# A change to a kernel

A Trainium2 kernel in raw Bass. Each change is traced through the code before it is run; then its result is given, and at the end why.

## The inputs

From the reference program:

~~~python
D_MODEL = 1024
BATCH = 1
SEQ = 512
DEPTH = 1
DEC_BATCH = 8
DEC_SEQ = 4
PAST_LEN = 1024
PAGE_SIZE = 128
HEAD_DIM = 64
N_HEADS = 8
KV_HEADS = 2
HPG = N_HEADS // KV_HEADS
ATTN_WIDTH = N_HEADS * HEAD_DIM
KV_WIDTH = KV_HEADS * HEAD_DIM
ROT_DIM = HEAD_DIM // 4
ROT_HALF = ROT_DIM // 2
ROPE_THETA = 500000.0
CMP_BLOCK = 32
CMP_STRIDE = 16
CMP_HIDDEN = 128
SEL_BLOCK = 64
TOP_N = 16
N_INIT_BLOCKS = 1
N_LOCAL_BLOCKS = 2
WINDOW = 512
QBLK = 128
GMLP_GROUPS = 4
CHUNK = 128
GMLP_GROUP_WIDTH = 128
GMLP_WIDTH = GMLP_GROUPS * GMLP_GROUP_WIDTH
N_BRANCH = 2
IN_WIDTH = ATTN_WIDTH + 6 * KV_WIDTH + 3 * N_HEADS + ATTN_WIDTH + 3 * GMLP_WIDTH + N_BRANCH * D_MODEL
NEG = -1e30
BIG = 1e30
EPS = 1e-6
kernel_name = 'nsa_gmlp_gated_hybrid_step'
~~~

The reference program's inputs, by name, type and shape:

~~~text
x_prompt: float32 [1, 512, 1024]
x_sample: float32 [8, 4, 1024]
cache_k_cmp: float32 [1, 80, 128, 2, 64]
cache_v_cmp: float32 [1, 80, 128, 2, 64]
cache_k_sel: float32 [1, 80, 128, 2, 64]
cache_v_sel: float32 [1, 80, 128, 2, 64]
cache_k_win: float32 [1, 8, 512, 2, 64]
cache_v_win: float32 [1, 8, 512, 2, 64]
page_table: int32 [8, 8]
norm_g: float32 [1, 1024]
w_in: float32 [1, 1024, 5400]
cmp_k_w1: float32 [1, 2048, 128]
cmp_k_b1: float32 [1, 128]
cmp_k_w2: float32 [1, 128, 64]
cmp_k_b2: float32 [1, 64]
cmp_v_w1: float32 [1, 2048, 128]
cmp_v_b1: float32 [1, 128]
cmp_v_w2: float32 [1, 128, 64]
cmp_v_b2: float32 [1, 64]
v_norm_g: float32 [1, 512]
v_norm_b: float32 [1, 512]
w_spatial: float32 [1, 4, 128, 128]
b_spatial: float32 [1, 4, 128]
w_pa: float32 [1, 512, 1024]
w_pb: float32 [1, 512, 1024]
w_o: float32 [1, 1024, 1024]
final_g: float32 [1024]
~~~

## The kernel

This version passes the check below. Parts that the changes do not touch are left out, as marked.

~~~python
from contextlib import ExitStack
import numpy as np
import concourse.bass as bass
from concourse import mybir
F32 = mybir.dt.float32
F32R = mybir.dt.float32r
I32 = mybir.dt.int32
U32 = mybir.dt.uint32
ALU = mybir.AluOpType
ACT = mybir.ActivationFunctionType
AX = mybir.AxisListType.X
P = 128
D = 1024
KD = D // P
TP, NB, TQ = 512, 8, 4
TS = NB * TQ
T = TP + TS
NT = TP // P
HALF = T // 2
G, J, H, DH = 2, 4, 8, 64
PAST, PAGE = 1024, 128
NCS = (PAST + TQ - 32) // 16 + 1
NCP = (TP - 32) // 16 + 1
NSEL = PAST // 64 + 1
QB = 4
NQ = NB // QB
NEG = -1e30
EPS = 1e-6
SCALE = DH ** -0.5
ROT = 16
THETA = 500000.0
C_Q, C_KCMP, C_KSEL, C_KWIN, C_GL, C_ZA, C_U, C_V, C_ZB, C_R = 0, 512, 768, 1024, 1280, 1304, 1816, 2328, 2840, 3352
SW = 280
SLOTS = [("B0", "tm", C_KCMP, 256), ("B1", "tm", C_KSEL, 256), ("C0", "tm", C_KWIN, 280),
# ... lines 35 to 42 left out
SLOT = {s[0]: n for n, s in enumerate(SLOTS)}
NRAW = 3
FINS = [NT] + list(range(NT))
FIN_CUT = 512
CONSTS = {}
def _layout(items):
    at = 0
    for name, width in items:
        CONSTS[name] = (at, at + width)
        at += width
    return at
NC_CONST = _layout([("ident", 128), ("causal", 512), ("cos_tok", 5 * ROT), ("sin_tok", 5 * ROT), ("cos_blk", NCS),
# ... lines 55 to 57 left out
def constants():
    c = np.zeros((P, NC_CONST), np.float32)
    def put(name, a):
        a = np.asarray(a, np.float32)
        c[:a.shape[0], CONSTS[name][0]:CONSTS[name][0] + a.shape[1]] = a
    p = np.arange(P)
    put("ident", np.eye(P))
    causal = np.zeros((P, 512), np.float32)
    causal[:, 384:] = np.where(np.arange(P)[None] <= p[:, None], 0.0, NEG)
    put("causal", causal)
    inv = np.power(np.float32(THETA), -np.arange(0, ROT, 2, dtype=np.float32) / np.float32(ROT)).astype(np.float32)
    cos, sin = np.zeros((P, 5, ROT), np.float32), np.zeros((P, 5, ROT), np.float32)
    for i in range(5):
        pos = (i * P + p if i < NT else PAST + p % TQ).astype(np.float32)
        ang = pos[:, None] * inv[None]
        cos[:, i], sin[:, i] = np.tile(np.cos(ang), (1, 2)), np.tile(np.sin(ang), (1, 2))
    put("cos_tok", cos.reshape(P, -1))
    put("sin_tok", sin.reshape(P, -1))
    ang = (np.arange(NCS) * 16 + 31).astype(np.float32)[None] * inv[:, None]
    cb, sb = np.ones((DH, NCS), np.float32), np.zeros((DH, NCS), np.float32)
    cb[:8], cb[8:16], sb[:8], sb[8:16] = np.cos(ang), np.cos(ang), -np.sin(ang), np.sin(ang)
    put("cos_blk", np.tile(cb, (2, 1)))
    put("sin_blk", np.tile(sb, (2, 1)))
    blk = np.arange(NCP) * 16 + 31
    put("cmp_mask", np.concatenate([np.where(blk[None] <= (i * P + p)[:, None], 0.0, NEG) for i in range(NT)], 1))
    put("row_mask", (p >= 31)[:, None])
    row_b, row_h, row_t = p // 32, p % 32 // 4, p % 4
    tok = np.arange(TS)
    for q in range(NQ):
        b = q * QB + row_b
        a, o = CONSTS["pick_rows"][0] + q * P, CONSTS["new_mask"][0] + q * TS
        c[:TS, a:a + P] = tok[:, None] == (b * TQ + row_t)[None]
        ok = (tok[None] // TQ == b[:, None]) & (tok[None] % TQ <= row_t[:, None])
        c[:, o:o + TS] = np.where(ok, 0.0, NEG)
    put("pick_head", row_h[:, None] == np.arange(H)[None])
    put("win_mask", np.where(np.arange(TQ)[None] <= row_t[:, None], NEG, 0.0))
    cs, ss = np.arange(NCS)[:, None] * 16, np.arange(NSEL)[None] * 64
    put("overlap", np.clip(np.minimum(cs + 32, ss + 64) - np.maximum(cs, ss), 0, None) / 32.0)
    put("block_no", np.tile(np.arange(1, 15), (P, 1)))
    put("repeat4", np.arange(TQ)[:, None] == tok[None] % TQ)
    put("same_batch", tok[:, None] // TQ == tok[None] // TQ)
    put("group_mod", (p % 16)[:, None])
    return c
PARAMS = {}
def _params(items):
    at = 0
    for name, width in items:
        PARAMS[name] = (at, at + width)
        at += width
    return at
N_PARAM = _params([("norm_g", D), ("v_g", 512), ("v_b", 512), ("b_sp", 512), ("w2k", DH), ("w2kr", DH), ("w2v", DH),
                   ("b1k", 1), ("b1v", 1), ("b2k", 1), ("b2kr", 1), ("b2v", P)])
BETWEEN_ROWS = {0: (0, 1, 0, 1), 1: (0, 1, 0, 1), 3: (0, 1, 0, 1), 4: (0, 1, 1, 1)}
BEFORE_LAST_HIDDEN, AFTER_LAST_HIDDEN = 1, 1
AFTER_KEYS = (1, 1, 2)
AFTER_STEP = [(1, 1, 1, 1, 1, 2),
              (1, 1, 1, 1, 1, 1)]
AFTER_FIRST_SCORES, AFTER_SCORES, BEFORE_LAST_PRODUCTS = 2, [1, 1, 1, 1, 3, 1, 1, 1, 1, 1, 1, 1, 1, 1, 2, 2], 3
def rows_of(s):
    return ("main", s, NT, 0)
def by_rows(g):
    return SLOTS[g[1]][1] in ("tm", "wo") and g[1] > 0 and g[2] == NT
def plan():
    order, groups = [], []
    for s, (name, kind, _, _) in enumerate(SLOTS):
        if kind in ("tm", "wo"):
            tiles = [("main", s, i, 0) for i in range(NT)]
            if s == 0:
                tiles += [("main", s, NT, 0), rows_of(1)]
            else:
                if name == "WO0":
                    tiles.insert(1, rows_of(s))
# ... lines 130 to 137 left out
    def main(count):
        for _ in range(count):
            if state["n"] >= len(groups):
                return
            g = groups[state["n"]]
            order.append(g)
            state["n"] += 1
            if by_rows(g):
                continue
            if g[1] == SLOT["V1"] and g[2]:
                order.append(("ln", g[2] - 1))
                if g[2] == NT - 1:
                    order.extend([("ln", NT - 1), ("ln", NT), ("lnr",)])
            at = [x for x in groups if x[1] == g[1] and not by_rows(x)].index(g)
            if 1 <= g[1] < len(SLOTS) - 1:
                step = 2 if len(g) == 5 else 1
                if at in (step, 2 * step):
                    order.append(("low", g[1] + 1, at // step - 1))
                if at in (0, step):
                    order.append(("split", g[1] + 1, at // step))
    order += [("norm", 0), ("split", 0, 0), ("low", 0, 0), ("hT", 0), ("split", 0, 1), ("low", 0, 1), ("norm", 1)]
    for i in range(NT + 1):
        if i < NT:
            order += [("hT", i + 1)]
        if i + 2 <= NT:
            order += [("norm", i + 2)]
        main(1)
        order += {0: [("load_params",)], 1: [("split", 1, 0)], 2: [("low", 1, 0), ("split", 1, 1)], 3: [("low", 1, 1)]}.get(i, [])
    order += [("out_cmp",), ("wsT",)]
    main(6)
    order += [("rope", 0)]
    main(4)
    order += [("kT", 0)]
    main(1)
    order += [("rope", 1), ("gates",)]
    main(4)
# ... lines 174 to 211 left out
    def products(keep):
        while len(pending) > keep:
            order.append(pending.pop(0))
    def turn_unit(u):
        for kt in range(units[u][0] + 1):
            order.append(("pt", u, kt))
            pending.append(("pp", u, kt))
            products(2)
# ... lines 220 to 275 left out
ORDER, UNITS = plan()
MAIN = [s for s in ORDER if s[0] == "main"]
MAIN_AT = {s: n for n, s in enumerate(MAIN)}
def freed_by(s):
    if SLOTS[s[1]][1] in ("wp", "wo") or SLOTS[s[1]][0][0] == "Z":
        return "dve"
    return "act"
def t_uses(s):
    kind = s[0]
    if kind == "hT":
        return ["dve", "dve"]
    if kind in ("wsT", "wbd", "kT", "kTs", "qTs", "gr", "sp", "s_turn", "s_imp", "s_out", "cs"):
        return ["dve"]
    if kind == "qT":
        return ["act"]
    if kind == "xt":
        return ["act" if s[2] % 2 else "dve"]
    if kind == "kt":
        return ["act" if s[2] == 2 or (s[2] + s[3]) % 2 == 0 else "dve"]
    if kind == "s_pv":
        return ["dve", "act", "dve", "act"]
    if kind == "ct":
        return ["act" if s[2] else "dve"]
    if kind == "pt":
        return ["act" if (s[1] + s[2]) % 2 else "dve"]
    return []
T_USE, T_AT = [], {}
# ... lines 303 to 305 left out
RING = 3
LOADS = [(w, b) for w in ("kc", "vc") for b in list(range(NB)) + ["p"]]
LOAD_AT = {x: n for n, x in enumerate(LOADS)}
KEY_RING = 2 * RING
KEYS = [("kt", q, c, b) for q in range(NQ) for c in range(3) for b in range(QB)]
KEY_AT = {x: n for n, x in enumerate(KEYS)}
PT_AT = {}
# ... lines 313 to 315 left out
NPT = 4
def part(c):
    return ("kc" if c < 3 else "vc"), c % 3
def load_turned(n):
    w, b = LOADS[n]
    c = (0 if w == "kc" else 3) + (2 if b == "p" else b // QB)
    return T_AT[("xt", c, 0 if b == "p" else 2 * (b % QB) + 1)] + 1
def key_freed(n):
    return load_turned(len(LOADS) - RING + n // 2) if n < KEY_RING else T_AT[KEYS[n - KEY_RING]] + 1
def raw_count(r):
    two = lambda n: SLOTS[n // 2][0].startswith("ZA") or (SLOTS[n // 2][1] == "wp" and n % 2 == 0)
    return sum(32 if two(n) else 16 for n in range(r % NRAW, r + 1, NRAW))
def slot_used(sl):
    return max(n for n, x in enumerate(MAIN) if x[1] == sl) + 1
def hid_count(c):
    return [0, 2, 4, 5, 7, 9, 10][c]
FN_AT = {x: n for n, x in enumerate(x for x in MAIN if SLOTS[x[1]][0][0] in "UZ")}
ROPE_STEPS = [12, 24, 36, 48]
N_OUT = 11
def nsa_gmlp_layer(nc, x_p, x_s, ck_cmp, cv_cmp, ck_sel, cv_sel, ck_win, cv_win, pages, w_in, w1k, w1v, w_sp,
                   w_pa, w_pb, w_o, final_g, params, consts, outs):
    (y_p, y_s, pk_cmp, pv_cmp, pk_sel, pv_sel, pk_win, pv_win,
     sk_cmp, sv_cmp, sk_sel, sv_sel, sk_win, sv_win, s_chunk) = outs
    ctx = ExitStack()
    with ctx:
        def sb(name, shape, dt=F32):
            return ctx.enter_context(nc.sbuf_tensor(name, shape, dt))
        def sem(name):
            return ctx.enter_context(nc.semaphore(name))
        h_hi, h_lo = sb("h_hi", [P, KD, T], F32R), sb("h_lo", [P, KD, T], F32R)
# ... lines 346 to 352 left out
        wsT = sb("wsT", [P, 4, P])
# ... lines 354 to 360 left out
        q_bd = sb("q_bd", [P, NB, G * J * TQ])
        k_newT = sb("k_newT", [P, 2, TS])
        o_row = sb("o_row", [P, P])
        tmp = sb("tmp", [P, 2, HALF])
        st = sb("st", [P, 128])
# ... lines 366 to 373 left out
        def placed(name, col, shape, dt=F32):
            return nc.alloc_sbuf_tensor_at(name, shape, dt, offset=at0 + 4 * col)
# ... lines 376 to 378 left out
        U = placed("U", 5376, [P, 13824])
        x_hi, x_lo = placed("x_hi", 0, [P, 8, T], F32R), placed("x_lo", 4352, [P, 8, T], F32R)
        def cs(name, rows=P):
            return cst[0:rows, CONSTS[name][0]:CONSTS[name][1]]
        def pm(name, rows=P):
            return prm[0:rows, PARAMS[name][0]:PARAMS[name][1]]
        ident = cs("ident")
        penalty = penalty_sb[:, :]
        x_in = U[:, 0:5120].rearrange("p (i c) -> p i c", i=5)
        junk = U[:, 5120:6144]
        sg_flat = sg[:, :, :].rearrange("p g t -> p (g t)")
        xg = [sg_flat[:, 0:1024], sg_flat[:, 1024:2048], U[:, 6144:7168], U[:, 8192:9216], U[:, 9216:10240]]
        kq = U[:, 0:5120].rearrange("p (i c) -> p i c", i=5)
        vg = U[:, 5120:7680].rearrange("p (i c) -> p i c", i=5)
        ws_raw = U[:, 7680:8192].rearrange("p (g s) -> p g s", g=4)
# ... lines 394 to 407 left out
        SEL, WIN, CMP = 0, 1056, 1600
# ... lines 409 to 412 left out
        def sig_at(b, d):
            n = 3 + 8 * b + d
            return sig[:, n if n < 16 else n - 16, :]
        xr_slots = U[:, 0:5120].rearrange("p (i c) -> p i c", i=5)
        xr = [xr_slots[:, (i + 4) % 5, :] for i in range(NT + 1)]
        bank = [ctx.enter_context(nc.psum_tensor(n, [P, 512], F32)) for n in ("m0", "m1", "t0", "t1", "s0", "s1", "s2", "o")]
        M, TB, S, O = bank[0:2], bank[2:4], bank[4:7], bank[7]
        x_loaded = [sem(f"x_loaded{n}") for n in range(NT + 1)]
        norm_g_loaded, ident_loaded, const_loaded, small_loaded = (sem("norm_g_loaded"), sem("ident_loaded"),
                                                                   sem("const_loaded"), sem("small_loaded"))
        raw_loaded = [sem(f"raw_loaded{n}") for n in range(NRAW)]
        w1_loaded = [sem("w1k_loaded"), sem("w1v_loaded")]
# ... lines 425 to 428 left out
        x_split, x_lo_done, fg_loaded = sem("x_split"), sem("x_lo_done"), sem("fg_loaded")
# ... lines 430 to 432 left out
        pads_zero, st_ready, mix_fn, pv_part, pt_used = (sem("pads_zero"), sem("st_ready"), sem("mix_fn"), sem("pv_part"),
                                                         sem("pt_used"))
        ssq_ready, root_in, root_done, h_ready = sem("ssq_ready"), sem("root_in"), sem("root_done"), sem("h_ready")
        hi_done, lo_done = sem("hi_done"), sem("lo_done")
        hT_hi = sem("hT_hi")
# ... lines 438 to 455 left out
        def count(which, upto, engine):
            return sum(1 for e in which[:upto] if e == engine)
        main_by = [freed_by(s) for s in MAIN]
        def wait_main_bank(eng, n):
            if n >= 2:
                e = main_by[n - 2]
                eng.wait_ge(main_act if e == "act" else main_dve, count(main_by, n - 1, e))
        def wait_t_bank(eng, t):
            if t >= 2:
                e = T_USE[t - 2]
                eng.wait_ge(t_act if e == "act" else t_dve, count(T_USE, t - 1, e))
        def wait_evacuated(eng, t):
            e = T_USE[t]
            eng.wait_ge(t_act if e == "act" else t_dve, count(T_USE, t + 1, e))
        def wait_keys_free(eng, q, c):
            if 3 * q + c:
                eng.wait_ge(qk_done, 3 * q + c)
            else:
                eng.wait_ge(out_done, 16 * N_OUT)
                eng.wait_ge(kc_ready, 6)
            if q and c == 0:
                eng.wait_ge(o_done, q)
        def wait_main_read(eng, s):
            n = MAIN_AT[s]
            e = main_by[n]
            eng.wait_ge(main_act if e == "act" else main_dve, count(main_by, n + 1, e))
        def wait_tmp_read(eng, k):
            s = list(FN_AT)[k]
            if SLOTS[s[1]][0].startswith("ZA"):
                wait_main_read(eng, s)
            else:
                eng.wait_ge(mix_fn, k + 1 - (8 if k >= 16 else 0))
        def tok(i):
            return slice(i * P, (i + 1) * P) if i < NT else slice(TP, T)
        def n_sp(i):
            return P if i < NT else TS
        def split_parts(sl, hf, r, w):
            ks = slice(4 * hf, 4 * hf + 4)
            hi, lo, x = w_hi[:, sl % 2, ks, 0:w], w_lo[:, sl % 2, ks, 0:w], raw[:, r, :, 0:w]
            if not SLOTS[sl][0].startswith("ZA"):
                return [(hi, lo, x)]
            xs = x.rearrange("p k (g j d) -> p k g j d", g=G, j=2)
            return [(*(a[:, :, j * P:(j + 1) * P].rearrange("p k (g d) -> p k g d", g=G) for a in (hi, lo)), xs[:, :, :, j, :])
                    for j in range(2)]
        def xt_parts(c, n, tb):
            if c % 3 == 2:
                return [(xtp[64 * r:64 * r + 64, :, g, :], tb[64 * g:64 * g + 64, 256 * r:256 * r + 256].rearrange("p (q m) -> p q m", q=4))
                        for r in range(2) for g in range(G)]
            b, r = divmod(n, 2)
            return [(xt[64 * r:64 * r + 64, :, g, b * P:(b + 1) * P], tb[64 * g:64 * g + 64, :].rearrange("p (q m) -> p q m", q=4))
                    for g in range(G)]
        def last_of(name):
            return ("main", SLOT[name], NT - 1 if SLOT[name] else NT, 0)
        def in_quarters(x):
            return x.rearrange("p (n j c) -> p j n c", n=4, j=4)
        x_rows = U[:, 3840:4096].rearrange("p (n c) -> p n c", n=4)
# ... lines 512 to 515 left out
        def _(sp):
            def load_raw(r):
                s, hf = divmod(r, 2)
                if s >= len(SLOTS):
                    return
                name, kind, c0, w = SLOTS[s]
                if r >= NRAW:
                    sp.wait_ge(lo_done, r - NRAW + 1)
                    g = rows_of((r - NRAW) // 2)
                    if by_rows(g):
                        sp.wait_ge(main_done, MAIN_AT[g] + 1)
                dst = raw[:, r % NRAW, :, 0:w]
                ks = slice(4 * hf, 4 * hf + 4)
                if name.startswith("ZA"):
                    n = int(name[2])
                    for g in range(G):
                        a = c0 + g * 256 + n * 128
                        sp.dma_start(raw[:, r % NRAW, :, g * 128:g * 128 + 128],
                                     w_dram[:, ks, a:a + 128]).then_inc(raw_loaded[r % NRAW], 16)
                elif kind == "wp" and hf == 0:
                    for g in range(G):
                        sp.dma_start(raw[64 * g:64 * g + 64, r % NRAW, :, 0:w],
                                     w_pa.rearrange("(g k d) n -> g d k n", g=G, k=J)[g, :, :, c0:c0 + w]).then_inc(raw_loaded[r % NRAW], 16)
                elif kind == "wp":
                    sp.dma_start(dst, w_pb.rearrange("(k p) n -> p k n", p=P)[:, :, c0:c0 + w]).then_inc(raw_loaded[r % NRAW], 16)
                elif kind == "wo":
                    sp.dma_start(dst, wo_dram[:, ks, c0:c0 + w]).then_inc(raw_loaded[r % NRAW], 16)
                else:
                    sp.dma_start(dst, w_dram[:, ks, c0:c0 + w]).then_inc(raw_loaded[r % NRAW], 16)
            def load_x(i):
                sp.dma_start(x_in[0:n_sp(i), i, :], x_p[tok(i), :] if i < NT else x_s).then_inc(x_loaded[i], 16)
            load_x(0)
            sp.dma_start(pm("norm_g"), params[:, 0:D]).then_inc(norm_g_loaded, 16)
            load_raw(0)
            sp.dma_start(ident, consts[:, 0:P]).then_inc(ident_loaded, 16)
            load_raw(1)
            load_x(1)
            load_x(2)
            load_x(3)
            load_raw(2)
            load_x(4)
            n_win = 0
            for s in ORDER:
                if s[0] == "low":
                    load_raw(2 * s[1] + s[2] + NRAW)
                elif s[0] == "load_params":
                    sp.dma_start(prm[:, D:N_PARAM], params[:, D:N_PARAM]).then_inc(const_loaded, 16)
                    sp.dma_start(cst[:, P:NC_CONST], consts[:, P:NC_CONST]).then_inc(const_loaded, 16)
                    sp.dma_start(pages_sb[:, :], pages).then_inc(small_loaded, 16)
                    sp.dma_start(ws_raw, w_sp).then_inc(small_loaded, 16)
                    sp.dma_start(w1_at[0], w1k.rearrange("(j p) n -> p j n", p=P)).then_inc(w1_loaded[0], 16)
                    sp.dma_start(w1_at[1], w1v.rearrange("(j p) n -> p j n", p=P)).then_inc(w1_loaded[1], 16)
                elif s[0] == "xt" and s[2] == 0 and s[1] % 3 < 2:
                    for b in range(2 * n_win, 2 * n_win + 2):
# ... lines 570 to 572 left out
                elif s[0] == "oz" and s[1] == NT - 1:
                    sp.wait_ge(pt_used, len(PT_AT))
                    sp.dma_start(xr[0][:, :], x_p[tok(0), :]).then_inc(xr_loaded[0], 16)
                    for j in range(4):
                        sp.dma_start(x_rows[32 * j:32 * j + 32, :, :], in_quarters(x_s)[:, j, :, :]).then_inc(xr_loaded[NT], 16)
                    sp.dma_start(pm("norm_g"), final_g).then_inc(fg_loaded, 16)
                elif s[0] == "load_x":
                    sp.wait_ge(main_done, MAIN_AT[("main", SLOT["P3"], 1, 1, 1)] + 1)
                    for i in range(1, NT):
                        sp.dma_start(xr[i][:, :], x_p[tok(i), :]).then_inc(xr_loaded[i], 16)
                elif s[0] == "fin":
                    i = s[1]
# ... lines 585 to 605 left out
            def rope(x, cos, sin, a, b):
                pool.tensor_tensor(a, x, cos, ALU.mult).then_inc(rope_step, 1)
                pool.tensor_tensor(b, x, sin, ALU.mult).then_inc(rope_step, 1)
                steps[0] += 2
                pool.wait_ge(rope_step, steps[0])
                nd = len(a.shape)
                lo, hi = (slice(None),) * (nd - 1) + (slice(0, 8),), (slice(None),) * (nd - 1) + (slice(8, 16),)
                pool.tensor_tensor(x[lo], a[lo], b[hi], ALU.subtract).then_inc(rope_step, 1)
                pool.tensor_tensor(x[hi], a[hi], b[lo], ALU.add).then_inc(rope_step, 1)
                steps[0] += 2
                pool.wait_ge(rope_step, steps[0])
# ... lines 617 to 629 left out
            def store(dst_p, dst_s, src_p, src_s, done):
                pool.dma_start(dst_p.rearrange("(i p) c -> p i c", p=P), src_p).then_inc(done, 16)
                pool.dma_start(dst_s, src_s).then_inc(out_done, 16)
# ... lines 633 to 645 left out
            def load_key(n):
                _, q, c, b = KEYS[n]
                pool.wait_ge(t_done, key_freed(n))
                slot, done = key_ring[:, n % KEY_RING, :], key_loaded[n % KEY_RING]
                b += QB * q
                if c == 2:
                    pool.dma_start(slot, ck_win[b].rearrange("(m r) c -> m (r c)", r=4)).then_inc(done, 16)
                else:
                    pool.indirect_dma_start(slot, None, ck_sel.rearrange("a (h c) -> (a h) c", h=2),
                                            bass.IndirectOffsetOnAxis(half_rows[:, c, b:b + 1], 0)).then_inc(done, 16)
            loaded, keys_loaded = [0], [0]
            def load_upto(n):
                while loaded[0] < min(n, len(LOADS)):
                    load(loaded[0])
                    loaded[0] += 1
            def load_keys_upto(n):
                while keys_loaded[0] < min(n, len(KEYS)):
                    load_key(keys_loaded[0])
                    keys_loaded[0] += 1
# ... lines 665 to 712 left out
        def _(act):
            for s in ORDER:
                kind = s[0]
                t = T_AT[s]
                if kind == "norm":
                    i = s[1]
                    r = n_sp(i)
                    if i == 0:
                        act.wait_ge(st_ready, 1)
                        nc.scalar.activation(st[:, 29:30], st[:, 29:30], ACT.Sqrt)
                    act.wait_ge(x_loaded[i], 16)
                    if i:
                        act.wait_ge(ssq_ready, i)
                    nc.scalar.activation(junk[0:r, :], x_in[0:r, i, :], ACT.Square,
                                         accum_out=st[0:r, i:i + 1]).then_inc(ssq_ready, 1)
                    act.wait_ge(root_in, i + 1)
                    nc.scalar.activation(st[0:r, 10 + i:11 + i], st[0:r, 5 + i:6 + i], ACT.Sqrt).then_inc(root_done, 1)
                elif kind == "split":
                    _, sl, hf = s
                    r, w = 2 * sl + hf, SLOTS[sl][3]
                    act.wait_ge(raw_loaded[r % NRAW], raw_count(r))
                    if sl >= 2:
                        act.wait_ge(main_done, slot_used(sl - 2))
                    for hi, lo, x in split_parts(sl, hf, r % NRAW, w):
                        ins = nc.scalar.copy(hi, x)
# ... lines 738 to 745 left out
                elif kind == "main" and SLOTS[s[1]][1] != "wp":
# ... lines 747 to 779 left out
                    elif mk == "tm":
                        i = s[2]
                        r = n_sp(i)
                        src = m[0:P, :] if i < NT else m[96:128, :]
                        if name == "B0":
                            nc.scalar.copy(kq[0:r, i, 256:512], src[:, 0:256]).then_inc(main_act, 1)
                        elif name == "B1":
                            nc.scalar.copy(kq[0:r, i, 0:128], src[:, 0:128])
                            nc.scalar.copy(v_tok[0:r, 0, i, :], src[:, 128:256]).then_inc(main_act, 1)
                        elif name == "C0":
                            nc.scalar.copy(kq[0:r, i, 128:256], src[:, 0:128])
                            nc.scalar.copy(v_tok[0:r, 1, i, :], src[:, 128:256])
                            nc.scalar.copy(gate[0:r, i, :], src[:, 256:280]).then_inc(main_act, 1)
                        elif name[0] == "A":
                            g = int(name[1])
# ... lines 795 to 918 left out
        def _(dve):
            v = nc.vector
            steps = [0]
            def seq(ins):
                steps[0] += 1
                ins.then_inc(dve_step, 1)
                dve.wait_ge(dve_step, steps[0])
            def inverse_root(root, x, a, done=None):
                seq(v.reciprocal(root, root))
                if x.shape[1] == 1:
                    seq(v.scalar_tensor_tensor(a, root, x, root, ALU.mult, ALU.mult))
                else:
                    seq(v.tensor_tensor(a, root, root, ALU.mult))
                    seq(v.tensor_tensor(a, a, x, ALU.mult))
                seq(v.tensor_scalar(a, a, -0.5, 1.5, ALU.mult, ALU.add))
                ins = v.tensor_tensor(root, root, a, ALU.mult)
                if done:
                    ins.then_inc(done, 1)
                else:
                    seq(ins)
            for s in ORDER:
                kind = s[0]
                t = T_AT[s]
                if kind == "norm":
                    i = s[1]
                    r = n_sp(i)
                    if i == 0:
                        v.memset(st[:, 0:30], 1.0).then_inc(st_ready, 1)
                    dve.wait_ge(ssq_ready, i + 1)
                    v.tensor_scalar(st[0:r, 5 + i:6 + i], st[0:r, i:i + 1], 1.0 / D, EPS, ALU.mult, ALU.add).then_inc(root_in, 1)
                    dve.wait_ge(root_done, i + 1)
                    inverse_root(st[0:r, 10 + i:11 + i], st[0:r, 5 + i:6 + i], st[0:r, 120:121])
                    if i == 0:
                        dve.wait_ge(norm_g_loaded, 16)
                    dve.wait_ge(x_loaded[i], 16)
                    v.scalar_tensor_tensor(xg[i][0:r, :], x_in[0:r, i, :], st[0:r, 10 + i:11 + i], pm("norm_g", r), ALU.mult, ALU.mult)\
                        .then_inc(h_ready, 1)
                elif kind == "out_cmp":
                    dve.wait_ge(small_loaded, 32)
                    dve.wait_ge(const_loaded, 32)
# ... lines 959 to 969 left out
                elif kind == "hT":
                    i = s[1]
                    n = n_sp(i)
                    for hf in range(2):
                        dve.wait_ge(hT_hi, 2 * i + hf + 1)
                        if i == NT:
                            v.tensor_copy(h_rows[:, 4 * hf:4 * hf + 4, :], TB[(t + hf) % 2][:, 0:4 * n].rearrange("p (k n) -> p k n", k=4))
                        v.tensor_tensor(h_lo[:, 4 * hf:4 * hf + 4, tok(i)],
                                        TB[(t + hf) % 2][:, 0:4 * n].rearrange("p (k n) -> p k n", k=4),
                                        h_hi[:, 4 * hf:4 * hf + 4, tok(i)].bitcast(F32), ALU.subtract).then_inc(t_dve, 1)
                elif kind == "wsT":
                    dve.wait_ge(t_done, t + 1)
                    v.tensor_copy(wsT[:, :, :], TB[t % 2][:, :].rearrange("p (g n) -> p g n", g=4)).then_inc(t_dve, 1)
                elif kind == "wbd":
                    dve.wait_ge(t_done, t + 1)
# ... lines 985 to 1032 left out
                    seq(v.scalar_tensor_tensor(x, x, st[0:r, 15 + i:16 + i], pm("v_g", r), ALU.subtract, ALU.mult))
                    v.scalar_tensor_tensor(x, x, st[0:r, 25 + i:26 + i], pm("v_b", r), ALU.mult, ALU.add).then_inc(vn_ready, 1)
# ... lines 1035 to 1276 left out
                elif kind == "fg":
                    i = s[1]
                    if i == 0:
                        dve.wait_ge(fg_loaded, 16)
                    dve.wait_ge(f_ssq, MAIN_AT[("main", SLOT["WO2"], i, 0)] - MAIN_AT[("main", SLOT["WO0"], 0, 0)] + 1)
                    x = xr[i][:, 0:768]
                    v.tensor_tensor(x, x, pm("norm_g")[:, 0:768], ALU.mult)
                    seq(v.tensor_reduce(st[:, i:i + 1], st[:, 20 + 4 * i:23 + 4 * i], AX, ALU.add))
                    seq(v.tensor_scalar(st[:, i:i + 1], st[:, i:i + 1], 1.0 / D, EPS, ALU.mult, ALU.add))
                elif kind == "fs":
                    dve.wait_ge(f_ssq, MAIN_AT[rows_of(SLOT["WO3"])] - MAIN_AT[("main", SLOT["WO0"], 0, 0)] + 1)
                    v.tensor_reduce(st[:, NT:NT + 1], st[:, 20 + 4 * NT:24 + 4 * NT], AX, ALU.add).then_inc(f_part, 1)
                elif kind == "fin":
# ... lines 1290 to 1302 left out
                    if k == 0:
                        dve.wait_ge(fg_loaded, 16)
                    if i == NT:
                        for j in range(4):
                            r = slice(32 * j, 32 * j + 32)
                            ins = v.scalar_tensor_tensor(x_rows[r, :, :], x_rows[r, :, :], root[r, :], in_quarters(pm("norm_g"))[r, j, :, :],
                                                         ALU.mult, ALU.mult)
                        ins.then_inc(f_out, 1)
                        continue
                    x = xr[i][:, 768:D]
                    v.scalar_tensor_tensor(x, x, root, pm("norm_g")[:, 768:D], ALU.mult, ALU.mult)
                    x = xr[i][:, FIN_CUT:768]
                    v.tensor_scalar(x, x, root, None, ALU.mult).then_inc(f_out, 1)
        @block.tensor
        def _(pe):
            mm = nc.tensor.matmul
            def passes(out, lhs, rhs, n, before=None):
                for k in range(n):
                    if before:
                        before(k)
                    for a, b in ((0, 0), (0, 1), (1, 0)):
                        ins = mm(out, lhs(a, k), rhs(b, k), start=(k == 0 and a + b == 0), stop=(k == n - 1 and a == 1))
                return ins
            for s in ORDER:
                kind = s[0]
                t = T_AT[s]
                tb = TB[t % 2]
                if kind in ("xt",) or t_uses(s):
                    wait_t_bank(pe, t)
                if kind == "hT":
                    i = s[1]
                    n = n_sp(i)
                    pe.wait_ge(h_ready, i + 1)
                    if i == 0:
                        pe.wait_ge(ident_loaded, 16)
                    for hf in range(2):
                        if hf:
                            wait_t_bank(pe, t + hf)
                        for k in range(4):
                            kk = 4 * hf + k
# ... lines 1343 to 1376 left out
                elif kind == "main":
# ... lines 1378 to 1403 left out
                    if mk in ("tm", "wo"):
                        i = s[2]
                        before = (lambda k: pe.wait_ge(m_lo, 2 * k + 2)) if s == ("main", SLOT["WO0"], 0, 0) else None
                        def before_first(k):
                            if k % 4 == 0:
                                wait_evacuated(pe, T_AT[("hT", i)] + k // 4)
                                pe.wait_ge(lo_done, 1 + k // 4)
                        if sl == 0:
                            before = before_first
                        c = tok(i) if i < NT else slice(T - P, T)
                        ins = passes(out[:, 0:w], lambda a, k: hx[a][:, k, c], lambda b, k: wx[b][:, sl % 2, k, 0:w], KD, before)
                    elif mk == "wp":
                        _, _, a_, hf, y = s
                        if sl == SLOT["P0"] and a_ == 0 and hf == 0:
# ... lines 1418 to 1538 left out
                    def turn(k):
                        c0 = (0, 0, 512, WIN)[k]
                        wait_t_bank(pe, t + k)
                        for m in range(4):
                            ins = pe.transpose(TB[(t + k) % 2][:, m * P:(m + 1) * P], ps[:, c0 + m * P:c0 + (m + 1) * P], ident)
                        ins.then_inc(t_done, 1)
# ... lines 1545 to 1617 left out
OUTS = [("y_p", (TP, D)), ("y_s", (TS, D)), ("pk_cmp", (TP, P)), ("pv_cmp", (TP, P)), ("pk_sel", (TP, P)),
        ("pv_sel", (TP, P)), ("pk_win", (TP, P)), ("pv_win", (TP, P)), ("sk_cmp", (TS, P)), ("sv_cmp", (TS, P)),
        ("sk_sel", (TS, P)), ("sv_sel", (TS, P)), ("sk_win", (NB, 512, P)), ("sv_win", (NB, 512, P)), ("s_chunk", (TS, 512))]
def kernel(x_prompt, x_sample, cache_k_cmp, cache_v_cmp, cache_k_sel, cache_v_sel, cache_k_win, cache_v_win, page_table,
# ... lines 1622 to 1625 left out
    A = np.asarray
    def rows(a, n=P):
        return np.ascontiguousarray(np.broadcast_to(A(a).reshape(1, -1), (n, A(a).size)))
    def turned(a):
        return np.concatenate([a[..., 8:16], a[..., 0:8], a[..., 16:]], -1)
    def column(a):
        return np.tile(A(a).reshape(-1, 1), (P // A(a).size, 1))
    params = np.zeros((P, N_PARAM), np.float32)
    for name, a in (("norm_g", rows(norm_g)), ("v_g", rows(v_norm_g)), ("v_b", rows(v_norm_b)), ("b_sp", rows(b_spatial)),
                    ("w2k", A(cmp_k_w2)[0]), ("w2kr", turned(A(cmp_k_w2)[0])), ("w2v", A(cmp_v_w2)[0]),
                    ("b1k", column(cmp_k_b1)), ("b1v", column(cmp_v_b1)), ("b2k", column(cmp_k_b2)),
                    ("b2kr", column(turned(A(cmp_k_b2)[0]))), ("b2v", rows(np.concatenate([A(cmp_v_b2)[0]] * 2)))):
        params[:, PARAMS[name][0]:PARAMS[name][1]] = a
    given = [
# ... lines 1640 to 1642 left out
        ("ck_win", A(cache_k_win).reshape(NB, 512, P)), ("cv_win", A(cache_v_win).reshape(NB, 512, P)),
        ("pages", np.repeat(A(page_table).T, P // (PAST // PAGE), axis=0)),
        ("w_in", A(w_in)[0]), ("w1k", A(cmp_k_w1)[0]), ("w1v", A(cmp_v_w1)[0]), ("w_sp", A(w_spatial)[0].transpose(1, 0, 2)),
        ("w_pa", A(w_pa)[0]), ("w_pb", A(w_pb)[0]), ("w_o", A(w_o)[0]), ("final_g", rows(final_g)),
        ("params", params), ("consts", constants()),
    ]
    nc = bacc.Bacc("TRN2", target_bir_lowering=False, num_devices=1)
    arrays, args = {}, []
    for name, a in given:
        a = np.ascontiguousarray(a)
        arrays["in_" + name] = a
        args.append(nc.dram_tensor("in_" + name, a.shape, mybir.dt.from_np(a.dtype), kind="ExternalInput").ap())
    outs = [nc.dram_tensor("out_" + name, shape, F32, kind="ExternalOutput").ap() for name, shape in OUTS]
# ... lines 1656 to 1665 left out
~~~

## The check

Each version is built for the chip and then run in the instruction-level simulator with its race detector on. The run must end, and the outputs must be finite and agree with the reference within bounds. A version can fail by a data race, a semaphore race, a deadlock, NaN or inf, wrong values, a read of memory that it has not written, or a refusal by the build. The simulator fills memory that was never written with NaN and refuses most reads of bytes that still belong to an earlier tile.

## Change 1, to the kernel above

~~~diff
--- before.py
+++ after.py
@@ -43,6 +43,8 @@
 SLOT = {s[0]: n for n, s in enumerate(SLOTS)}
 NRAW = 3
 FINS = [NT] + list(range(NT))
+FIRST = [0, 1, NT, 2, 3]
+WARM = 20
 FIN_CUT = 512
 CONSTS = {}
 def _layout(items):
@@ -105,7 +107,7 @@
         PARAMS[name] = (at, at + width)
         at += width
     return at
-N_PARAM = _params([("norm_g", D), ("v_g", 512), ("v_b", 512), ("b_sp", 512), ("w2k", DH), ("w2kr", DH), ("w2v", DH),
+N_PARAM = _params([("final_g", D), ("v_g", 512), ("v_b", 512), ("b_sp", 512), ("w2k", DH), ("w2kr", DH), ("w2v", DH),
                    ("b1k", 1), ("b1v", 1), ("b2k", 1), ("b2kr", 1), ("b2v", P)])
 BETWEEN_ROWS = {0: (0, 1, 0, 1), 1: (0, 1, 0, 1), 3: (0, 1, 0, 1), 4: (0, 1, 1, 1)}
 BEFORE_LAST_HIDDEN, AFTER_LAST_HIDDEN = 1, 1
@@ -123,7 +125,10 @@
         if kind in ("tm", "wo"):
             tiles = [("main", s, i, 0) for i in range(NT)]
             if s == 0:
-                tiles += [("main", s, NT, 0), rows_of(1)]
+                a, b = tiles, [("main", 1, i, 0) for i in range(NT)]
+                tiles = [a[0], a[1], b[0], b[1], ("main", 0, NT, 0), rows_of(1), a[2], a[3], b[2], rows_of(2), b[3]]
+            elif s == 1:
+                continue
             else:
                 if name == "WO0":
                     tiles.insert(1, rows_of(s))
@@ -149,24 +154,31 @@
                 if g[2] == NT - 1:
                     order.extend([("ln", NT - 1), ("ln", NT), ("lnr",)])
             at = [x for x in groups if x[1] == g[1] and not by_rows(x)].index(g)
-            if 1 <= g[1] < len(SLOTS) - 1:
+            if 2 <= g[1] < len(SLOTS) - 1:
                 step = 2 if len(g) == 5 else 1
                 if at in (step, 2 * step):
                     order.append(("low", g[1] + 1, at // step - 1))
                 if at in (0, step):
                     order.append(("split", g[1] + 1, at // step))
-    order += [("norm", 0), ("split", 0, 0), ("low", 0, 0), ("hT", 0), ("split", 0, 1), ("low", 0, 1), ("norm", 1)]
-    for i in range(NT + 1):
-        if i < NT:
-            order += [("hT", i + 1)]
-        if i + 2 <= NT:
-            order += [("norm", i + 2)]
-        main(1)
-        order += {0: [("load_params",)], 1: [("split", 1, 0)], 2: [("low", 1, 0), ("split", 1, 1)], 3: [("low", 1, 1)]}.get(i, [])
-    order += [("out_cmp",), ("wsT",)]
-    main(6)
-    order += [("rope", 0)]
+    order += [("warm",), ("sq", 0), ("ms", 0, 0), ("split", 0, 0), ("split", 0, 1), ("prod", 0), ("low", 0, 0), ("hT", 0),
+              ("sq", 1), ("ms", 1, 1), ("low", 0, 1), ("load_params",), ("prod", 1), ("split", 1, 0)]
+    main(1)
+    order += [("hT", 1), ("low", 1, 0), ("split", 1, 1), ("low", 1, 1), ("sq", NT), ("sq", 2), ("sq", 3), ("ms", 2, NT)]
+    main(2)
+    order += [("prod", NT), ("hT", NT), ("prod", 2)]
+    main(1)
+    order += [("hT", 2), ("prod", 3)]
+    main(1)
+    order += [("hT", 3)]
     main(4)
+    order += [("split", 2, 0)]
+    main(1)
+    order += [("low", 2, 0), ("split", 2, 1)]
+    main(1)
+    order += [("low", 2, 1)]
+    order += [("out_cmp",), ("wsT",), ("rope", 0)]
+    main(4)
+    order += [("load_w1",)]
     order += [("kT", 0)]
     main(1)
     order += [("rope", 1), ("gates",)]
@@ -333,7 +345,7 @@
 ROPE_STEPS = [12, 24, 36, 48]
 N_OUT = 11
 def nsa_gmlp_layer(nc, x_p, x_s, ck_cmp, cv_cmp, ck_sel, cv_sel, ck_win, cv_win, pages, w_in, w1k, w1v, w_sp,
-                   w_pa, w_pb, w_o, final_g, params, consts, outs):
+                   w_pa, w_pb, w_o, norm_g, final_g, params, consts, outs):
     (y_p, y_s, pk_cmp, pv_cmp, pk_sel, pv_sel, pk_win, pv_win,
      sk_cmp, sv_cmp, sk_sel, sv_sel, sk_win, sv_win, s_chunk) = outs
     ctx = ExitStack()
@@ -387,6 +399,7 @@
         x_in = U[:, 0:5120].rearrange("p (i c) -> p i c", i=5)
         junk = U[:, 5120:6144]
         sg_flat = sg[:, :, :].rearrange("p g t -> p (g t)")
+        g_row, ones = pm("final_g", 1), tmp[:, 0, 0:P]
         xg = [sg_flat[:, 0:1024], sg_flat[:, 1024:2048], U[:, 6144:7168], U[:, 8192:9216], U[:, 9216:10240]]
         kq = U[:, 0:5120].rearrange("p (i c) -> p i c", i=5)
         vg = U[:, 5120:7680].rearrange("p (i c) -> p i c", i=5)
@@ -418,6 +431,7 @@
         bank = [ctx.enter_context(nc.psum_tensor(n, [P, 512], F32)) for n in ("m0", "m1", "t0", "t1", "s0", "s1", "s2", "o")]
         M, TB, S, O = bank[0:2], bank[2:4], bank[4:7], bank[7]
         x_loaded = [sem(f"x_loaded{n}") for n in range(NT + 1)]
+        g_spread = sem("g_spread")
         norm_g_loaded, ident_loaded, const_loaded, small_loaded = (sem("norm_g_loaded"), sem("ident_loaded"),
                                                                    sem("const_loaded"), sem("small_loaded"))
         raw_loaded = [sem(f"raw_loaded{n}") for n in range(NRAW)]
@@ -505,7 +519,7 @@
             return [(xt[64 * r:64 * r + 64, :, g, b * P:(b + 1) * P], tb[64 * g:64 * g + 64, :].rearrange("p (q m) -> p q m", q=4))
                     for g in range(G)]
         def last_of(name):
-            return ("main", SLOT[name], NT - 1 if SLOT[name] else NT, 0)
+            return ("main", SLOT[name], NT - 1, 0)
         def in_quarters(x):
             return x.rearrange("p (n j c) -> p j n c", n=4, j=4)
         x_rows = U[:, 3840:4096].rearrange("p (n c) -> p n c", n=4)
@@ -545,15 +559,12 @@
             def load_x(i):
                 sp.dma_start(x_in[0:n_sp(i), i, :], x_p[tok(i), :] if i < NT else x_s).then_inc(x_loaded[i], 16)
             load_x(0)
-            sp.dma_start(pm("norm_g"), params[:, 0:D]).then_inc(norm_g_loaded, 16)
             load_raw(0)
-            sp.dma_start(ident, consts[:, 0:P]).then_inc(ident_loaded, 16)
             load_raw(1)
             load_x(1)
-            load_x(2)
-            load_x(3)
             load_raw(2)
-            load_x(4)
+            for i in FIRST[2:]:
+                load_x(i)
             n_win = 0
             for s in ORDER:
                 if s[0] == "low":
@@ -563,6 +574,7 @@
                     sp.dma_start(cst[:, P:NC_CONST], consts[:, P:NC_CONST]).then_inc(const_loaded, 16)
                     sp.dma_start(pages_sb[:, :], pages).then_inc(small_loaded, 16)
                     sp.dma_start(ws_raw, w_sp).then_inc(small_loaded, 16)
+                elif s[0] == "load_w1":
                     sp.dma_start(w1_at[0], w1k.rearrange("(j p) n -> p j n", p=P)).then_inc(w1_loaded[0], 16)
                     sp.dma_start(w1_at[1], w1v.rearrange("(j p) n -> p j n", p=P)).then_inc(w1_loaded[1], 16)
                 elif s[0] == "xt" and s[2] == 0 and s[1] % 3 < 2:
@@ -575,7 +587,7 @@
                     sp.dma_start(xr[0][:, :], x_p[tok(0), :]).then_inc(xr_loaded[0], 16)
                     for j in range(4):
                         sp.dma_start(x_rows[32 * j:32 * j + 32, :, :], in_quarters(x_s)[:, j, :, :]).then_inc(xr_loaded[NT], 16)
-                    sp.dma_start(pm("norm_g"), final_g).then_inc(fg_loaded, 16)
+                    sp.dma_start(pm("final_g"), final_g).then_inc(fg_loaded, 16)
                 elif s[0] == "load_x":
                     sp.wait_ge(main_done, MAIN_AT[("main", SLOT["P3"], 1, 1, 1)] + 1)
                     for i in range(1, NT):
@@ -714,19 +726,23 @@
             for s in ORDER:
                 kind = s[0]
                 t = T_AT[s]
-                if kind == "norm":
+                if kind == "warm":
+                    nc.scalar.dma_start(g_row, norm_g).then_inc(norm_g_loaded, 16)
+                    nc.scalar.dma_start(ident, consts[:, 0:P]).then_inc(ident_loaded, 16)
+                    act.wait_ge(st_ready, 1)
+                    nc.scalar.activation(st[:, 29:30], st[:, 29:30], ACT.Sqrt)
+                elif kind == "sq":
                     i = s[1]
                     r = n_sp(i)
-                    if i == 0:
-                        act.wait_ge(st_ready, 1)
-                        nc.scalar.activation(st[:, 29:30], st[:, 29:30], ACT.Sqrt)
                     act.wait_ge(x_loaded[i], 16)
                     if i:
-                        act.wait_ge(ssq_ready, i)
+                        act.wait_ge(ssq_ready, FIRST.index(i))
                     nc.scalar.activation(junk[0:r, :], x_in[0:r, i, :], ACT.Square,
                                          accum_out=st[0:r, i:i + 1]).then_inc(ssq_ready, 1)
-                    act.wait_ge(root_in, i + 1)
-                    nc.scalar.activation(st[0:r, 10 + i:11 + i], st[0:r, 5 + i:6 + i], ACT.Sqrt).then_inc(root_done, 1)
+                elif kind == "ms":
+                    a, b = s[1], s[2] + 1
+                    act.wait_ge(root_in, min(a, 2) + 1)
+                    nc.scalar.activation(st[:, 10 + a:10 + b], st[:, 5 + a:5 + b], ACT.Sqrt).then_inc(root_done, 1)
                 elif kind == "split":
                     _, sl, hf = s
                     r, w = 2 * sl + hf, SLOTS[sl][3]
@@ -780,7 +796,7 @@
                     elif mk == "tm":
                         i = s[2]
                         r = n_sp(i)
-                        src = m[0:P, :] if i < NT else m[96:128, :]
+                        src = m[0:r, :]
                         if name == "B0":
                             nc.scalar.copy(kq[0:r, i, 256:512], src[:, 0:256]).then_inc(main_act, 1)
                         elif name == "B1":
@@ -939,20 +955,27 @@
             for s in ORDER:
                 kind = s[0]
                 t = T_AT[s]
-                if kind == "norm":
+                if kind == "warm":
+                    v.memset(st[:, 0:30], 1.0).then_inc(st_ready, 1)
+                    v.memset(ones, 1.0).then_inc(st_ready, 1)
+                elif kind == "ms":
+                    a, b = s[1], s[2] + 1
+                    dve.wait_ge(ssq_ready, min(b, 2) if b <= 2 else NT + 1)
+                    v.tensor_scalar(st[:, 5 + a:5 + b], st[:, a:b], 1.0 / D, EPS, ALU.mult, ALU.add).then_inc(root_in, 1)
+                elif kind == "prod":
                     i = s[1]
                     r = n_sp(i)
+                    if i != 2 and i != 3:
+                        a, b = (2, NT + 1) if i == NT else (i, i + 1)
+                        dve.wait_ge(root_done, min(a, 2) + 1)
+                        inverse_root(st[:, 10 + a:10 + b], st[:, 5 + a:5 + b], st[:, 120:120 + b - a])
                     if i == 0:
-                        v.memset(st[:, 0:30], 1.0).then_inc(st_ready, 1)
-                    dve.wait_ge(ssq_ready, i + 1)
-                    v.tensor_scalar(st[0:r, 5 + i:6 + i], st[0:r, i:i + 1], 1.0 / D, EPS, ALU.mult, ALU.add).then_inc(root_in, 1)
-                    dve.wait_ge(root_done, i + 1)
-                    inverse_root(st[0:r, 10 + i:11 + i], st[0:r, 5 + i:6 + i], st[0:r, 120:121])
-                    if i == 0:
-                        dve.wait_ge(norm_g_loaded, 16)
+                        dve.wait_ge(g_spread, 1)
                     dve.wait_ge(x_loaded[i], 16)
-                    v.scalar_tensor_tensor(xg[i][0:r, :], x_in[0:r, i, :], st[0:r, 10 + i:11 + i], pm("norm_g", r), ALU.mult, ALU.mult)\
-                        .then_inc(h_ready, 1)
+                    for hf in range(2):
+                        c = slice(512 * hf, 512 * hf + 512)
+                        v.scalar_tensor_tensor(xg[i][0:r, c], x_in[0:r, i, c], st[0:r, 10 + i:11 + i], S[hf][0:r, :], ALU.mult, ALU.mult)\
+                            .then_inc(h_ready, 1)
                 elif kind == "out_cmp":
                     dve.wait_ge(small_loaded, 32)
                     dve.wait_ge(const_loaded, 32)
@@ -971,7 +994,7 @@
                     i = s[1]
                     n = n_sp(i)
                     for hf in range(2):
-                        dve.wait_ge(hT_hi, 2 * i + hf + 1)
+                        dve.wait_ge(hT_hi, 2 * FIRST.index(i) + hf + 1)
                         if i == NT:
                             v.tensor_copy(h_rows[:, 4 * hf:4 * hf + 4, :], TB[(t + hf) % 2][:, 0:4 * n].rearrange("p (k n) -> p k n", k=4))
                         v.tensor_tensor(h_lo[:, 4 * hf:4 * hf + 4, tok(i)],
@@ -1280,7 +1303,7 @@
                         dve.wait_ge(fg_loaded, 16)
                     dve.wait_ge(f_ssq, MAIN_AT[("main", SLOT["WO2"], i, 0)] - MAIN_AT[("main", SLOT["WO0"], 0, 0)] + 1)
                     x = xr[i][:, 0:768]
-                    v.tensor_tensor(x, x, pm("norm_g")[:, 0:768], ALU.mult)
+                    v.tensor_tensor(x, x, pm("final_g")[:, 0:768], ALU.mult)
                     seq(v.tensor_reduce(st[:, i:i + 1], st[:, 20 + 4 * i:23 + 4 * i], AX, ALU.add))
                     seq(v.tensor_scalar(st[:, i:i + 1], st[:, i:i + 1], 1.0 / D, EPS, ALU.mult, ALU.add))
                 elif kind == "fs":
@@ -1305,12 +1328,12 @@
                     if i == NT:
                         for j in range(4):
                             r = slice(32 * j, 32 * j + 32)
-                            ins = v.scalar_tensor_tensor(x_rows[r, :, :], x_rows[r, :, :], root[r, :], in_quarters(pm("norm_g"))[r, j, :, :],
+                            ins = v.scalar_tensor_tensor(x_rows[r, :, :], x_rows[r, :, :], root[r, :], in_quarters(pm("final_g"))[r, j, :, :],
                                                          ALU.mult, ALU.mult)
                         ins.then_inc(f_out, 1)
                         continue
                     x = xr[i][:, 768:D]
-                    v.scalar_tensor_tensor(x, x, root, pm("norm_g")[:, 768:D], ALU.mult, ALU.mult)
+                    v.scalar_tensor_tensor(x, x, root, pm("final_g")[:, 768:D], ALU.mult, ALU.mult)
                     x = xr[i][:, FIN_CUT:768]
                     v.tensor_scalar(x, x, root, None, ALU.mult).then_inc(f_out, 1)
         @block.tensor
@@ -1329,13 +1352,23 @@
                 tb = TB[t % 2]
                 if kind in ("xt",) or t_uses(s):
                     wait_t_bank(pe, t)
-                if kind == "hT":
+                if kind == "warm":
+                    pe.wait_ge(pads_zero, 1)
+                    zeros = q_bd[:, 0:4, :].rearrange("p b n -> p (b n)")
+                    for _ in range(WARM):
+                        mm(O[:, 0:P], zeros, zeros, start=True, stop=True)
+                    pe.wait_ge(st_ready, 2)
+                    pe.wait_ge(norm_g_loaded, 16)
+                    for hf in range(2):
+                        ins = mm(S[hf][:, :], ones[0:1, :], g_row[:, 512 * hf:512 * hf + 512], start=True, stop=True)
+                    ins.then_inc(g_spread, 1)
+                elif kind == "hT":
                     i = s[1]
                     n = n_sp(i)
-                    pe.wait_ge(h_ready, i + 1)
                     if i == 0:
                         pe.wait_ge(ident_loaded, 16)
                     for hf in range(2):
+                        pe.wait_ge(h_ready, 2 * FIRST.index(i) + hf + 1)
                         if hf:
                             wait_t_bank(pe, t + hf)
                         for k in range(4):
@@ -1410,8 +1443,8 @@
                                 pe.wait_ge(lo_done, 1 + k // 4)
                         if sl == 0:
                             before = before_first
-                        c = tok(i) if i < NT else slice(T - P, T)
-                        ins = passes(out[:, 0:w], lambda a, k: hx[a][:, k, c], lambda b, k: wx[b][:, sl % 2, k, 0:w], KD, before)
+                        c = tok(i)
+                        ins = passes(out[0:n_sp(i), 0:w], lambda a, k: hx[a][:, k, c], lambda b, k: wx[b][:, sl % 2, k, 0:w], KD, before)
                     elif mk == "wp":
                         _, _, a_, hf, y = s
                         if sl == SLOT["P0"] and a_ == 0 and hf == 0:
@@ -1631,7 +1664,7 @@
     def column(a):
         return np.tile(A(a).reshape(-1, 1), (P // A(a).size, 1))
     params = np.zeros((P, N_PARAM), np.float32)
-    for name, a in (("norm_g", rows(norm_g)), ("v_g", rows(v_norm_g)), ("v_b", rows(v_norm_b)), ("b_sp", rows(b_spatial)),
+    for name, a in (("v_g", rows(v_norm_g)), ("v_b", rows(v_norm_b)), ("b_sp", rows(b_spatial)),
                     ("w2k", A(cmp_k_w2)[0]), ("w2kr", turned(A(cmp_k_w2)[0])), ("w2v", A(cmp_v_w2)[0]),
                     ("b1k", column(cmp_k_b1)), ("b1v", column(cmp_v_b1)), ("b2k", column(cmp_k_b2)),
                     ("b2kr", column(turned(A(cmp_k_b2)[0]))), ("b2v", rows(np.concatenate([A(cmp_v_b2)[0]] * 2)))):
@@ -1643,7 +1676,7 @@
         ("ck_win", A(cache_k_win).reshape(NB, 512, P)), ("cv_win", A(cache_v_win).reshape(NB, 512, P)),
         ("pages", np.repeat(A(page_table).T, P // (PAST // PAGE), axis=0)),
         ("w_in", A(w_in)[0]), ("w1k", A(cmp_k_w1)[0]), ("w1v", A(cmp_v_w1)[0]), ("w_sp", A(w_spatial)[0].transpose(1, 0, 2)),
-        ("w_pa", A(w_pa)[0]), ("w_pb", A(w_pb)[0]), ("w_o", A(w_o)[0]), ("final_g", rows(final_g)),
+        ("w_pa", A(w_pa)[0]), ("w_pb", A(w_pb)[0]), ("w_o", A(w_o)[0]), ("norm_g", A(norm_g).reshape(1, D)), ("final_g", rows(final_g)),
         ("params", params), ("consts", constants()),
     ]
     nc = bacc.Bacc("TRN2", target_bir_lowering=False, num_devices=1)
~~~

### Trace

**1. Hunks in diff order.**
- `FIRST = [0, 1, NT, 2, 3]` and `WARM = 20` are new constants.
- Parameter columns 0:1024 are renamed `final_g`.
- `plan()` interleaves slots 0 and 1, places `rows_of(2)` there and replaces `norm` by `warm`, `sq`, `ms` and `prod`. `load_w1` is split from `load_params`.
- A `norm_g` argument, `g_row`, `ones` (inside `tmp`) and semaphore `g_spread` are added. `last_of("B0")` becomes tile 3.
- SP gives up the norm_g and ident loads and loads x as 0, 1, 4, 2, 3. The ACT queue takes those two loads.
- ACT and DVE norm work is regrouped over `st`, and DVE reads gains from PSUM `S[0]` and `S[1]`.
- `hT_hi` and `h_ready` waits are indexed by `FIRST`.
- PE gains warm matmuls into `O` and a broadcast into `S`. The tile NT output shrinks to `out[0:32]`, read as `m[0:r]`.
- Host side: the norm_g row leaves `params` and becomes an input.

**2. Main order.** The slot 0 list is a0, a1, b0, b1, a4, rows1, a2, a3, b2, rows2, b3, numbered 0 to 10. The `main` calls take 1, 2, 1, 1, 4, 1, 1, which is 11. Old code took 5 + 6 = 11 before `rope 0`, so later calls start at the same count. a1 and b0 follow `hT 1`; b1 follows a1; a4 follows `hT 4`; a2 and a3 follow `hT 3`. `before_first` waits for each slot 0 tile's transpose, and every slot 1 tile comes after the slot 0 tile with the same index. Slot 1 is skipped by `continue`. Whether the generic code also emits `rows_of(2)` for slot 2 lies in omitted lines 130 to 137.

**3. Does `last_of("B0")` still name the last one?** a3 is number 7 and a4 is number 4. `wait_main_read` counts evacuations through number 7 on ACT, so a4 is included. The new return value is correct.

**4. Raw weights.** `low(0,0)` triggers `load_raw(3)` and `low(0,1)` triggers `load_raw(4)`, waiting on `lo_done` 1 and 2. `low(1,0)` triggers r=5, which waits for `lo_done` 3 and `main_done` 6 (rows1). `low(1,1)` triggers r=6, waiting for 4 and again 6. rows1 needs r=2 and 3, both issued earlier, so there is no cycle. rows2 needs r=4 and 5; r=5 depends on rows1 only. `low(2,0)` triggers r=7, gated by `lo_done` 5 and `main_done` 10, so raw slot 1 survives until rows2 has read it. `split(2,0)` waits for `slot_used(0)` = 8 and stands after number 8. The open point is rows2's own wait on PE: `low(2,1)` now follows rows2, so a wait for `lo_done` 6 there would stop the machine. That wait is in lines 1378 to 1403, left out. Its operand is raw, guarded for reuse by `main_done`, which fits a `raw_loaded` wait but does not prove it.

**5. Norm handshake.** `ssq_ready` follows 0, 1, 4, 2, 3. The `sq` waits are none, 1, 2, 3, 4, so `junk` rewrites are ordered.

`ms(0,0)`: DVE waits for 1, `root_in` reaches 1, ACT waits for 1. `ms(1,1)`: b=2, wait 2, `root_in` 2. `ms(2,4)`: b=5, wait 5, `root_in` 3, and ACT waits for `min(2,2)+1` = 3. The `prod` waits on `root_done` are 1, 2, and 3 for tile 4.

Tiles 2 and 3 skip the root. Is it ready? `prod 4` runs first and covers columns 12:15, each step under `seq`. The scratch is 120:123, within 128. Width 3 takes the `tensor_tensor` branch with matching shapes.

**6. Full-partition statistics.** `ms(2,4)` reads `st[:, 2:5]`, while tile 4 writes only rows 0:32 of column 4. Rows 32:128 hold 1.0 from `v.memset(st[:, 0:30], 1.0)`, and ACT passes `st_ready` before any `sq`. No NaN arises.

**7. Does `st_ready` admit two meanings?** Both increments come from DVE, whose queue the Trainium skill's TensorE page calls strict FIFO. ACT's wait for 1 is met by the first memset. PE's wait for 2 needs both, including `ones`. The wait values have one meaning each.

**8. Gain broadcast.** `ones[0:1, :]` is [1,128] and `g_row` half is [1,512], both fp32 from partition 0. Output [128,512] is exactly one bank, matching the one-bank rule of the Trainium skill's PSUM page. Each matmul has `start=True`. The increment sits on the second matmul; matmuls complete in program order, so both banks are ready at `g_spread` 1. `norm_g_loaded` reaches 16 from the ACT DMA before the read. The product 1.0·g over K=1 gives g.

`prod` has one PSUM input, `S[hf][0:r, :]`, plus SBUF data and a scalar, which is legal. Does a later score matmul overwrite `S` too early? `prod 3` raises `h_ready` to 10, and PE's `hT 3`, half 1, waits for 2·4+1+1 = 10. That PE wait orders every later use of `S`.

**9. h_ready and hT_hi.** Tile 4 has index 2, so the PE waits are 5 and 6, matching the increments of `prod 4`. Tile 2 gives 7 and 8. Half 0 covers columns 0:512, exactly transposes k=0..3. The printed DVE waits `2 * FIRST.index(i) + hf + 1` fit two increments per `hT`. ACT's copy branch is unprinted and may rely on `t`, which follows ORDER.

**10. Overlap of `kq` with `x_in`.** Tile i of `kq` covers tile i of `x_in`. Evacuation of a_i or b_i needs `hT i`, hence both `h_ready` increments of `prod i`. rows1 writes tile 4 after `hT 4`. `ws_raw` at 7680:8192 misses the xg ranges.

**11. Warm matmuls.** `q_bd[:, 0:4, :]` flattens to [128,128]. PE waits for `pads_zero` 1. Its increment, and whether it covers `q_bd`, are unprinted. A later `q_bd` write comes after PE-signalled work. `O` has no reader before PE rewrites it. `ones` in `tmp` is safe: `tmp` reuse by another engine follows main results that PE signals after these matmuls.

**12. Renamed parameter.** `g_row` fills only row 0. Final readers wait for `fg_loaded` 16, whose DMA writes all rows, and PE's early read is long complete. `load_params` writes from D upward and leaves ident alone. PE waits for `ident_loaded`. The host argument order, `norm_g` then `final_g`, matches the signature.

**13. Small NT tile.** `c = tok(4)` is 512:544, giving 32 stationary columns and `out[0:32, 0:256]`; ACT reads `m[0:32]`. Writer and reader agree. How row groups evacuate is partly in lines 747 to 779; if they used the printed `tm` branch, the partition change would matter, but nothing printed shows it.

**14. `load_w1`.** The old load was issued earlier without a guard against x or xg use. Its consumers wait on `w1_loaded` somewhere after `kT`. SP may block first on row groups, which need no w1 data. No cycle shows.

**15. Weighing.** No printed line yields a fault. The riskiest new access is DVE's read of `S`, closed by `dve.wait_ge(g_spread, 1)` and, for reuse, by the `h_ready` wait of `hT 3`. Residual doubt sits in the unprinted row-group waits and the cover of `pads_zero`. The forecast is a pass.

Verdict before the run: it passes the check (chance of passing: 83 in 100).

### Result

The version passed the check. It also gave the right result on a Trainium2 chip.

## Why change 1 passed

A near version read memory that it had not written, or went out of bounds:

~~~text
RuntimeError: Attempt to read data for sbuf tensor h_hi (id: 6) accessed memory that's partially uninitialized
~~~

From that version to this one:

~~~diff
--- before.py
+++ after.py
@@ -797,5 +797,5 @@
                         i = s[2]
                         r = n_sp(i)
-                        src = m[0:P, :] if i < NT else m[96:128, :]
+                        src = m[0:r, :]
                         if name == "B0":
                             nc.scalar.copy(kq[0:r, i, 256:512], src[:, 0:256]).then_inc(main_act, 1)
@@ -1444,6 +1444,6 @@
                         if sl == 0:
                             before = before_first
-                        c = tok(i) if i < NT else slice(T - P, T)
-                        ins = passes(out[:, 0:w], lambda a, k: hx[a][:, k, c], lambda b, k: wx[b][:, sl % 2, k, 0:w], KD, before)
+                        c = tok(i)
+                        ins = passes(out[0:n_sp(i), 0:w], lambda a, k: hx[a][:, k, c], lambda b, k: wx[b][:, sl % 2, k, 0:w], KD, before)
                     elif mk == "wp":
                         _, _, a_, hf, y = s
~~~

The place most likely to break was slot 0's tile NT. `plan()` now puts `("main", 0, NT, 0)` at number 4, before `("hT", 3)`. Besides `lo_done`, `before_first` waits only for `T_AT[("hT", i)] + k // 4`, the transposes of the tile itself.

The near version read `slice(T - P, T)`, columns 416:544 of `h_hi`. Columns 512:544 are tile 4's. Columns 416:512 belong to tile 3, which `hT 3` writes only later, and no tile writes them earlier. The message fits: `h_hi` "partially uninitialized". It does not name the instruction, but the only slice of `h_hi` that the repair changes is this matmul's.

In the passing version `c = tok(i)` reads only 512:544, which the wait on `hT 4` covers. `out[0:n_sp(i), 0:w]` and `src = m[0:r, :]` move writer and reader together to partitions 0:32.

The kernel before the change read the same wide slice, but slot 0's tile 4 came last, after `hT 3` and after tile 3's own wait for it.

The rule is the checker's, from the task and the message: no unwritten byte may be read by an ordinary matmul's operand. The 96 extra columns fed only output rows 0:96, and ACT read `m[96:128, :]`, so by the code they would not alter the result on a chip (not run).

The trace in hindsight. The forecast was right, but no step reached the decisive risk. Step 2 had the order and the wait for `hT`, and step 13 had 512:544 against `out[0:32, 0:256]`. Neither said that the old slice would now reach tile 3's columns 416:512 before `hT 3`. Step 15 ranked the read of `S` as riskiest instead. Steps 4, 11 and 14 lean on left-out lines: the wait of rows2, the cover of `pads_zero`, later writes of `q_bd` and `tmp`, and the place of `w1_at` with its consumers. Step 14's "without a guard against x or xg use" is a guess. The pass settles rows2's wait as no deadlock and `q_bd` as written before the warm matmuls.

To carry over. When tiles are reordered so that a partial tile runs before its neighbour, check whether its operand slice is widened into the neighbour's columns, and compare that slice with what the tile's wait covers.
